# A change to a kernel

A Trainium2 kernel in raw Bass. Each change is traced through the code before it is run; then its result is given, and at the end why.

## The inputs

From the reference program:

~~~python
D_MODEL = 1024
BATCH = 1
SEQ = 512
DEPTH = 2
GRID_W = 64
CTX_LEN = 256
F32 = jnp.float32
EPS = 1e-6
NEG = -1e30
N_MOD = 9
FFN_RESIDUAL = 0.5
D_FF = 256 * math.ceil(8 * D_MODEL / 3 / 256)
HEAD_DIM = 64
A_Q_HEADS = D_MODEL // (2 * HEAD_DIM)
A_KV_HEADS = max(1, A_Q_HEADS // 4)
WINDOW = 128
BLOCK = 128
ROPE_BASE = 10000.0
R_DIM = 64
R_HEADS = D_MODEL // (2 * R_DIM)
R_CHUNK = 128
R_MIN_EXP = 5.0
A_Q_W = A_Q_HEADS * HEAD_DIM
A_KV_W = A_KV_HEADS * HEAD_DIM
R_W = R_HEADS * R_DIM
Q_WIDTHS = (A_Q_W, R_W, R_W)
KV_WIDTHS = (A_KV_W, A_KV_W, R_W, R_W)
Q_SIDE = sum(Q_WIDTHS)
IN_W = Q_SIDE + sum(KV_WIDTHS)
MIX_W = A_Q_W + R_W
HY_EMB = 33
HY_ORDER = 64
HY_SHORT = 3
HY_MAX_DECAY = math.log(1e-2) / 0.3
HY_MIN_DECAY = math.log(1e-2) / 1.5
N_EVEN = (DEPTH + 1) // 2
N_ODD = DEPTH // 2
kernel_name = 'hybrid_swa_retention_hyena_prefix_dit'
_drawn_inputs = setup_inputs
def setup_inputs(seed: int = 0) -> dict:
    key = jax.random.key(seed)
    ks = iter(jax.random.split(key, 32))
    D = D_MODEL
    def nrm(shape, s):
        return jax.random.normal(next(ks), shape, F32) * s
    expo = jnp.arange(R_HEADS, dtype=F32) + R_MIN_EXP
    decay0 = jnp.log(2.0 ** expo - 1.0)
    return {
        'x': nrm((BATCH, SEQ, D), 1.0),
        'c': nrm((BATCH, D), 1.0),
        'ctx': nrm((BATCH, CTX_LEN, D), 1.0),
        'c_ctx': nrm((D,), 1.0),
        'w_mod': nrm((DEPTH, D, N_MOD * D), 0.5 * D ** -0.5),
        'b_mod': nrm((DEPTH, N_MOD * D), 0.02),
        'norm_pre': 1.0 + nrm((DEPTH, 3, D), 0.02),
        'norm_post': 1.0 + nrm((DEPTH, 3, D), 0.02),
        'ffn_gate': nrm((DEPTH, 2, D, D_FF), D ** -0.5),
        'ffn_up': nrm((DEPTH, 2, D, D_FF), D ** -0.5),
        'ffn_down': nrm((DEPTH, 2, D_FF, D), D_FF ** -0.5),
        'mix_w_in': nrm((N_EVEN, D, IN_W), D ** -0.5),
        'attn_sink': nrm((N_EVEN, A_Q_HEADS), 0.5),
        'ret_decay': decay0 + nrm((N_EVEN, 2, R_HEADS), 0.1),
        'mix_w_out': nrm((N_EVEN, MIX_W, D), MIX_W ** -0.5),
        'hy_w_in': nrm((N_ODD, D, 3 * D), D ** -0.5),
        'hy_b_in': nrm((N_ODD, 3 * D), 0.02),
        'hy_short_w': nrm((N_ODD, HY_SHORT, 3 * D), HY_SHORT ** -0.5),
        'hy_short_b': nrm((N_ODD, 3 * D), 0.02),
        'hy_f0': nrm((N_ODD, HY_EMB, HY_ORDER), HY_EMB ** -0.5),
        'hy_fb0': nrm((N_ODD, HY_ORDER), 0.1),
        'hy_f1': nrm((N_ODD, HY_ORDER, HY_ORDER), HY_ORDER ** -0.5),
        'hy_fb1': nrm((N_ODD, HY_ORDER), 0.1),
        'hy_f2': nrm((N_ODD, HY_ORDER, HY_ORDER), HY_ORDER ** -0.5),
        'hy_fb2': nrm((N_ODD, HY_ORDER), 0.1),
        'hy_f3': nrm((N_ODD, HY_ORDER, 2 * D), 0.05 * HY_ORDER ** -0.5),
        'hy_freq': 1.0 + nrm((N_ODD, HY_ORDER), 0.02),
        'hy_bias': nrm((N_ODD, D), 1.0),
        'hy_w_out': nrm((N_ODD, D, D), D ** -0.5),
    }
def setup_inputs(seed=0):
    import zlib
    import numpy as np
    out = dict(_drawn_inputs(seed))
    spreads = {}
    factors = {'norm_pre': 3.172,
     'norm_post': 5.307,
     'attn_sink': 64.0,
     'hy_b_in': 6.024,
     'hy_short_b': 5.597,
     'hy_fb0': 4.56,
     'hy_fb1': 4.791,
     'hy_fb2': 2.941,
     'hy_freq': 8.0}
    for name, (base, spread) in spreads.items():
        noise = np.random.default_rng([zlib.crc32(name.encode()), seed]).standard_normal(out[name].shape)
        drawn = base * np.exp(spread * noise) if base else spread * noise
        out[name] = jnp.asarray(drawn.astype(out[name].dtype))
    for name, factor in factors.items():
        out[name] = (out[name] * factor).astype(out[name].dtype)
    return out
~~~

## The kernel

This version passes the check below. Parts that the changes do not touch are left out, as marked.

~~~python
from contextlib import ExitStack
import math
import numpy as np
import concourse.bass as bass
from concourse import mybir
F32 = mybir.dt.float32
F32R = mybir.dt.float32r
ALU = mybir.AluOpType
ACT = mybir.ActivationFunctionType
AX = mybir.AxisListType
P = 128
D = 1024
KT = D // P
SEQ = 512
CTX = 256
ALL = SEQ + CTX
D_FF = 2816
FT = D_FF // P
HALF_TILES = (12, 10)
HEAD = 64
HEADS = 8
EPS = 1e-6
NEG = -1e30
QK_SCALE = HEAD ** -0.5
RING = 4
BANKS = 4
IN_TILES = 22
MASK_W = 3 * P
HB = 256
POS_TILES = 8
HID = 64
EMB = 33
PAIRS = 8
PARTS = 12
# ... lines 35 to 41 stand in the diff
WITH_CTX = AK + AV + RV + RK
ROTATED = [t for t in FIRST if t in AK + AQ + RQ]
FIRST_CTX = FIRST.index(AK[0])
FIRST_SPLITS = [()] + [(n + 3,) for n in range(1, len(FIRST) - 1)] + [()]
KEY_TILES = ALL // P
PAIRS_QK = HEADS // 2 * (SEQ // P)
CHUNKS = SEQ // P
def make_slots():
    slots = [("rot", [t], SEQ) for t in RQ[3:]]
    for (a, b), rows, ctx in ((RK[0:2], "rot", "keys"), (RK[2:4], "rot", "keys"), (RV[0:2], "val", "val_ctx"), (RV[2:4], "val", "val_ctx")):
        slots += [(rows, [a], SEQ), (ctx, [a, b], CTX), (rows, [b], SEQ)]
    return slots + [("gate", [t], SEQ) for t in RG[1:]]
SLOTS = make_slots()
LAST_SLOT = {t: s for s, (_, ts, _) in enumerate(SLOTS) for t in ts}
FIRST_SLOT = {t: s for s, (_, ts, _) in reversed(list(enumerate(SLOTS))) for t in ts}
SLOT_START = {s: t for t, s in FIRST_SLOT.items()}
PARTIAL = [s for s, (_, ts, _) in enumerate(SLOTS) if LAST_SLOT[ts[-1]] > s]
ROT_SLOTS = [s for s, (kind, _, _) in enumerate(SLOTS) if kind == "rot"]
VAL_SLOTS = [s for s, (kind, _, _) in enumerate(SLOTS) if kind in ("val", "val_ctx")]
COPY_SLOTS = [s for s, (kind, _, _) in enumerate(SLOTS) if kind != "rot"]
ALL_ROT, ALL_VAL = len(ROTATED) + len(ROT_SLOTS), 1 + len(VAL_SLOTS)
HC_DONE = len(PARTIAL)
TURN_AT = [5, 6, 7, 8, 10, 12, 14, 16]
FORWARD_AT = 17
CONV_PARTS = ((0, 0), (0, 1), (1, 0), (1, 1))
def hy_block(n):
    return divmod(n, 2) if n < 16 else (n - 16, 2)
def rot_index(s):
    return len(ROTATED) + ROT_SLOTS.index(s)
def val_index(s):
    return 1 + VAL_SLOTS.index(s)
def window(p):
    t, n = divmod(p, 4)
    lo, hi = max(n - 1, 0), min(n + 2, SEQ // P)
    return t, n, lo, hi, (hi - lo) * P + CTX
def stepped(eng, n, body, unrolled=False):
    body(0, False)
    if unrolled:
        for i in range(1, n - 1):
            body(i, False)
    elif n > 2:
        with eng.Fori(1, n - 1) as i:
            body(i, False)
    body(n - 1, True)
class Stage:
    def __init__(self, src, blocks, cols, mods=None):
        self.src, self.blocks, self.cols, self.mods = src, blocks, cols, mods
        self.first = 0
        self.unrolled = False
        self.quad = False
        self.following = None
class Mods:
    def __init__(self, first, layer, v, steps, who=0, other=None):
        self.first, self.layer, self.v, self.steps, self.who, self.other = first, layer, v, steps, who, other or {}
    def at(self, i):
        if isinstance(i, int) and i in self.other:
            v, who = self.other[i]
            return v, who
        return self.v + i, self.who
def build(nc, io):
    stages = []
    def stage(name, src, blocks, cols, mods=None):
        s = Stage(src, blocks, cols, mods)
        s.first = stages[-1][1].first + stages[-1][1].blocks if stages else 0
# ... lines 106 to 123 stand in the diff
    hy_out = stage("hy_out", io["hy_out"], KT, 1024)
    ffns.append([stage("gu", io["gate_up"][3, 0:24], 24, 1024),
                 stage("dn", io["down_a"][3], 16, 768),
                 stage("gu", io["gate_up"][3, 24:44], 20, 1024),
                 stage("dn", io["down_b"][3], 16, 640)])
    total_blocks = stages[-1][1].first + stages[-1][1].blocks
    for s, following in ((mix_out, ffns[2][0]), (ffns[2][3], ffns[3][0]), (ffns[3][3], hy_in), (hy_out, ffns[4][0])):
        s.following, following.quad = following, True
        s.unrolled = True
    def cols_of(b):
        return next(s.cols for _, s in stages if s.first <= b < s.first + s.blocks)
    with ExitStack() as ctx:
        def sb(name, shape, dt=F32):
            return ctx.enter_context(nc.sbuf_tensor(name, shape, dt))
        def sem(name):
            return ctx.enter_context(nc.semaphore(name))
        with ExitStack() as r:
            taper = r.enter_context(nc.sbuf_tensor("taper", [P, 4, 2, 512], F32))
            pos = r.enter_context(nc.sbuf_tensor("pos", [P, 512], F32))
            hid_w = r.enter_context(nc.sbuf_tensor("hid_w", [P, 3, P], F32))
            hid = r.enter_context(nc.sbuf_tensor("hid", [P, 512], F32))
            hid_arg_t = r.enter_context(nc.sbuf_tensor("hid_arg_t", [P, 512], F32))
            turns = r.enter_context(nc.sbuf_tensor("turns", [P, 512], F32))
            c_wide = r.enter_context(nc.sbuf_tensor("c_wide", [P, KT, 32], F32))
        with ExitStack() as r:
            h_hi = r.enter_context(nc.sbuf_tensor("h_hi", [P, KT, SEQ], F32R))
            h_lo = r.enter_context(nc.sbuf_tensor("h_lo", [P, KT, SEQ], F32R))
        filt = sb("filt", [P, 3, 4, 512])
        term = sb("term", [P, 2, 1024])
        x = sb("x", [P, KT, SEQ])
        raw = sb("raw", [P, RING, 1024])
        with ExitStack() as r:
            w_hi = r.enter_context(nc.sbuf_tensor("w_hi", [P, RING, 1024], F32R))
        spare_hi = sb("spare_hi", [P, RING, 1024])
        with ExitStack() as r:
            w_lo = r.enter_context(nc.sbuf_tensor("w_lo", [P, RING, 1024], F32R))
        spare_lo = sb("spare_lo", [P, RING, 1024])
        idle_hi, idle_lo = (v[:, 0:2, :].rearrange("p b c -> p (b c)") for v in (spare_hi, spare_lo))
        mod = sb("mod", [P, 2, NMOD, 2, KT])
        gain_in = sb("gain_in", [P, 2, 3, 2, KT])
        gain_out = sb("gain_out", [P, 2, 3, 2, KT])
        b_mod = sb("b_mod", [P, 2, NMOD, KT])
        g_pre = sb("g_pre", [P, 2, 3, KT])
        g_post = sb("g_post", [P, 2, 3, KT])
        c_cols = sb("c_cols", [P, KT, 2])
        mod_cols = sb("mod_cols", [P, KT])
        ident = sb("ident", [P, P])
        ones = sb("ones", [P, P])
        eps = sb("eps", [P, 1])
        prod = sb("prod", [P, 2, SEQ])
        square = sb("square", [P, 2, SEQ])
        sumsq = sb("sumsq", [P, SEQ])
        rms = sb("rms", [P, 4])
        rinv = sb("rinv", [P, 4])
# ... lines 178 to 375 left out
        def _(sp):
# ... lines 377 to 399 left out
            def run_stage(s):
                first = s.first
                def step(i, last):
                    for j in range(4):
                        load_block(first + 4 * i + j, j, first, s.src[4 * i + j])
                    if s is ffns[0][0] and isinstance(i, int) and not last:
                        store_filter()
                if s.blocks % 4 == 0:
                    stepped(sp, s.blocks // 4, step)
                else:
                    for b in range(s.blocks):
                        load_block(first + b, b, first, s.src[b])
            for ss in ffns[0:2]:
# ... lines 413 to 416 left out
            for ss in ffns[2:4]:
# ... lines 418 to 422 left out
            for s in ffns[4]:
# ... lines 424 to 429 left out
        def _(pe):
# ... lines 431 to 481 left out
            def side_by_side(blocks):
                if blocks == 2:
# ... lines 484 to 492 left out
            def gate_up(s, T, beside=lambda i: None, paired_done=lambda: None):
# ... lines 494 to 496 left out
                def step(i, last):
                    paired = isinstance(i, int) and i == 0
# ... lines 499 to 527 left out
                stepped(pe, s.blocks // 4, step, s.unrolled)
                at["p"] += s.blocks
                at["f"] += s.blocks // 2
            def down(s, T, tiles, beside=lambda i: None, bank_of_sums=None):
# ... lines 532 to 534 left out
                def step(i, last):
                    for dd in range(2):
                        bank = DOWN_BANK[dd]
                        if dd or not isinstance(i, int) or i:
# ... lines 539 to 559 left out
                stepped(pe, s.blocks // 4, step, s.unrolled)
                at["p"] += s.blocks // 2
# ... lines 562 to 620 left out
            def ffn(ss, T):
                at["h"] += KT
                gate_up(ss[0], T)
                down(ss[1], T, HALF_TILES[0])
                gate_up(ss[2], T)
# ... lines 626 to 631 left out
            def first_ffns():
                sx, sc = ffns[0:2]
                at["h"] += KT
                def ctx_norm(i):
                    if not isinstance(i, int):
# ... lines 637 to 641 left out
                gate_up(sx[0], SEQ, ctx_norm, lambda: pe.wait_ge(filt_ready, PARTS))
                down(sx[1], SEQ, HALF_TILES[0])
                keep_busy(8)
                gate_up(sx[2], SEQ)
# ... lines 646 to 651 left out
                gate_up(sc[0], CTX, beside)
                norm_sums(SEQ, 0, CTX_STAT)
                def spread(i):
                    if isinstance(i, int) and i == 0:
                        norm_spread(SEQ)
                down(sc[1], CTX, HALF_TILES[0], spread)
                gate_up(sc[2], CTX)
# ... lines 659 to 923 left out
            def project(s, d0=0, ready=None):
                for d in range(d0, s.blocks):
# ... lines 926 to 942 left out
            ffn(ffns[2], SEQ)
            ffn(ffns[3], SEQ)
# ... lines 945 to 1022 left out
            ffn(ffns[4], SEQ)
        @block.scalar
        def _(act):
# ... lines 1026 to 1044 left out
            def gate_up(s, T, beside=lambda i, j: None):
                b0, p0, f0 = s.first, at["p"], at["f"]
                def step(i, last):
                    for j in range(2):
                        if s.quad and isinstance(i, int) and i == 0:
# ... lines 1050 to 1060 left out
                stepped(act, s.blocks // 4, step, s.unrolled)
                at["p"] += s.blocks
                at["f"] += s.blocks // 2
# ... lines 1064 to 1083 left out
            def down(s, T, final, beside=lambda i, j: None, gain=None, far=False):
# ... lines 1085 to 1107 left out
                stepped(act, s.blocks // 4, step, s.unrolled)
                at["p"] += s.blocks // 2
# ... lines 1110 to 1140 left out
            def first_ffns():
                sx, sc = ffns[0:2]
                def ctx_norm(i, j):
                    if isinstance(i, int) and (i, j) == (0, 1):
                        norm(CTX, True)
                def ctx_row(i, dd):
                    if isinstance(i, int) and (i, dd) == (0, 0):
                        act.wait_ge(c_ctx_row_loaded, 16)
                        act.activation(c_ctx_row, c_ctx_row, ACT.Silu).then_inc(c_ready, 1)
                gate_up(sx[0], SEQ, ctx_norm)
                down(sx[1], SEQ, False, ctx_row)
                gate_up(sx[2], SEQ)
# ... lines 1153 to 1164 left out
                gate_up(sc[0], CTX, square_out)
# ... lines 1166 to 1168 left out
                gate_up(sc[2], CTX)
# ... lines 1170 to 1175 left out
            def ffn(ss, T, layer, i, who):
                adaln_in(T, layer, i, who, h_hi)
                act.activation(warm[:, :], eps[:, :], ACT.Silu)
                gate_up(ss[0], T)
                def row_again(i, dd):
                    if ss is ffns[2] and isinstance(i, int) and (i, dd) == (0, 0):
# ... lines 1182 to 1184 left out
                gate_up(ss[2], T)
# ... lines 1186 to 1431 left out
            ffn(ffns[2], SEQ, 0, 2, 0)
            ffn(ffns[3], SEQ, 1, 0, 0)
# ... lines 1434 to 1478 left out
                    if d == 0:
                        act.wait_ge(yf_ready, 4)
                    act.activation(h_hi[:, d, :], u_t[:, d, :], ACT.Copy).then_inc(g_hi_ready, 1)
            hyena()
            project(hy_out, gain_out[:, 1, 1, 0, :])
            fused_norm(hy_out)
            ffn(ffns[4], SEQ, 1, 2, 0)
        @block.vector
        def _(dve):
            at = {"p": 0, "f": 0, "norm": 0, "xr": 0, "pre": 0, "step": 0, "z": 3, "fused": 0}
            pending = None
            dve.memset(ones[:, :], 1.0).then_inc(zeroed, 1)
            dve.memset(eps[:, :], EPS).then_inc(zeroed, 1)
            dve.memset(c_wide[:], 0.0).then_inc(zeroed, 1)
            dve.sem_inc(lo_split, RING)
            dve.sem_inc(result_read, BANKS)
            def split_lo(b0, i, cols):
                slot = b0 % RING
                dve.wait_ge(hi_split, b0 + 4 * i + 1)
                ins = dve.tensor_tensor(w_lo[:, slot, 0:cols], raw[:, slot, 0:cols], w_hi[:, slot, 0:cols].bitcast(F32),
                                        ALU.subtract)
                ins.then_inc(lo_split, 1)
            def ahead(s, i, rel, last):
                if last and s.first + 4 * i + rel >= total_blocks:
                    return
                cols = cols_of(s.first + 4 * i + rel) if last else s.cols
                split_lo(s.first + rel, i, cols)
            def mod_copy(g):
                dve.wait_ge(mod_used, RING + 8 * g + 8)
                dve.tensor_copy(mod_row[:, :], psum[:, MODP, 0:256]).then_inc(mod_row_ready, 1)
            def mod_finish(g, layer, v):
                dve.wait_ge(mod_turned, g + 1)
                turned = psum[:, MODT, 0:256].rearrange("p (h j c) -> p c j h", h=2, j=4)
                for who in range(2):
                    dst = mod[:, layer, bass.ds(v, 1), who, :].rearrange("p o (j h) -> p (o j) h", h=2)
                    bias = b_mod[:, layer, bass.ds(v, 1), :].rearrange("p o (j h) -> p (o j) h", h=2)
                    ins = dve.tensor_tensor(dst, turned[:, who], bias, ALU.add)
                ins.then_inc(mod_ready, 1)
            def mod_add(g, who, ks):
                row = c_ctx_row if who else c_row[:]
                if who:
                    dve.wait_ge(c_ready, 3)
                for k in ks:
                    dve.wait_ge(mod_landed[k % RING], 16 * (2 * g + k // RING + 1))
                    if k == 0 and (not isinstance(g, int) or g > 2):
                        dve.wait_ge(mod_ready, g)
                    src = mod_raw[:, k % RING, :]
                    dve.scalar_tensor_tensor(src, src, 1.0, row, ALU.mult, ALU.mult,
                                             accum_out=mod_cols[:, k:k + 1]).then_inc(mod_used, 1)
            def mod_keep(mods, i):
                v, who = mods.at(i)
                dve.wait_ge(mod_used, KT * (mods.first + i) + RING + KT)
                dve.tensor_tensor(mod[:, mods.layer, bass.ds(v, 1), who, :], mod_cols[:].rearrange("p (o k) -> p o k", o=1),
                                  b_mod[:, mods.layer, bass.ds(v, 1), :], ALU.add).then_inc(mod_ready, 1)
# ... lines 1533 to 1539 stand in the diff
                    pending = None
# ... lines 1541 to 1547 stand in the diff
                    q, half = divmod(n, 2)
                    c, t = divmod(q, 4)
                    dve.wait_ge(taps_sum, n + 1)
                    dve.wait_ge(taper_landed[q % 4], 16 * (q // 4 + 1))
                    dve.tensor_tensor(taps[c][:, 4 * half + t, :], psum[:, 2 * (q % 2) + half, :], taper[:, q % 4, half, :],
                                      ALU.mult).then_inc(taps_ready, 1)
            def make_part(n):
                c, d, ri = n // 6, n // 2 % 3, n % 2
                dve.wait_ge(part_sum, n + 1)
                dve.wait_ge(odd_ready, n + 1)
                if c:
                    dve.wait_ge(filt_stored[d], 16)
                even, odd = psum[:, 2 * ri, :], odd_part[:, n % 4, :]
                dve.tensor_tensor(made[:, d, 2 * ri, :], even, odd, ALU.add)
                if ri == 0:
                    ins = dve.tensor_tensor(made[:, d, 1, :], even, odd, ALU.subtract)
                else:
                    ins = dve.scalar_tensor_tensor(made[:, d, 3, :], even, -1.0, odd, ALU.mult, ALU.add)
                ins.then_inc(filt_ready, 1)
            def gain_pre(layer, i):
                dve.wait_ge(mod_ready, MODS_FOR[layer, i, SCALE])
                for who in range(2 if (layer, i) < (0, 2) else 1):
                    ins = dve.scalar_tensor_tensor(gain_in[:, layer, i, who, :], mod[:, layer, 3 * i + SCALE, who, :], 1.0,
                                                   g_pre[:, layer, i, :], ALU.add, ALU.mult)
                ins.then_inc(dve_step, 1)
            def gain_post(layer, i, w):
                dve.wait_ge(mod_ready, MODS_FOR[layer, i, GATE])
                for who in range(2 if (layer, i) < (0, 1) else 1):
                    ins = dve.scalar_tensor_tensor(gain_out[:, layer, i, who, :], mod[:, layer, 3 * i + GATE, who, :], w,
                                                   g_post[:, layer, i, :], ALU.mult, ALU.mult)
                ins.then_inc(dve_step, 1)
            def hidden(layer):
                two_pi = 2.0 * math.pi
                c1 = 6.28125
                c2 = float((np.float32(two_pi - c1).view(np.uint32) & np.uint32(0xFFFFF000)).view(np.float32))
                c3 = two_pi - c1 - c2
                magic = 1.5 * 2 ** 23
                edge = float(np.nextafter(np.float32(math.pi), np.float32(0)))
                a, k = hid_arg_t, turns[:, :]
                dve.wait_ge(hid_sum, layer + 1)
                seq(dve.tensor_scalar(a[:, :], psum[:, 0, :], fb[:, layer:layer + 1], fb[:, 3:4],
                                      ALU.add, ALU.mult))
                seq(dve.tensor_scalar(k, a[:, :], 1.0 / two_pi, magic, ALU.mult, ALU.add))
                seq(dve.tensor_scalar(k, k, magic, None, ALU.subtract))
                for c in (c1, c2, c3):
                    seq(dve.scalar_tensor_tensor(a[:, :], k, -c, a[:, :], ALU.mult, ALU.add))
                dve.tensor_scalar(a[:, :], a[:, :], -edge, edge, ALU.max, ALU.min).then_inc(hid_arg, 1)
            def gate_up(s, T, beside=lambda i, j: None):
                nonlocal pending
                b0, p0, f0 = s.first, at["p"], at["f"]
                def step(i, last):
                    for j in range(2):
                        if s.quad and isinstance(i, int) and i == 0:
                            ahead(s, i, 4 + j, last)
                        else:
                            ahead(s, i, 2 * j + 2, last)
                            ahead(s, i, 2 * j + 3, last)
                        bank = (p0 + 2 * j + 1) % 4
                        dve.wait_ge(block_done, RING + b0 + 4 * i + 2 * j + 2)
                        dve.wait_ge(silu_ready, f0 + 2 * i + j + 1)
                        ins = dve.tensor_tensor(prod[:, j, 0:T], psum[:, bank, 0:T], silu[:, j, 0:T], ALU.mult)
                        ins.then_inc(result_read, 2)
                        dve.wait_ge(act_hi_ready, f0 + 2 * i + j + 1)
                        dve.wait_ge(result_read, BANKS + p0 + 4 * i + 2 * j + 2)
                        fl = bass.ds(2 * i + j, 1)
                        dve.tensor_tensor(act_lo[:, fl, 0:T], prod[:, j:j + 1, 0:T], act_hi[:, fl, 0:T].bitcast(F32),
                                          ALU.subtract).then_inc(act_ready, 1)
                        mods_of(s, i, j)
                        beside(i, j)
# ... lines 1617 to 1623 stand in the diff
                if d == 0:
                    dve.tensor_copy(sumsq[:, 0:T], square[:, 0, 0:T]).then_inc(square_used, 1)
                    return
                dve.tensor_tensor(sumsq[:, 0:T], sumsq[:, 0:T], square[:, d % 2, 0:T], ALU.add).then_inc(square_used, 1)
            def gained(s, d, gain):
                sum2, sum3, cross, slots = gain_buffers(s)
                g0 = GAIN_OPS * at["fused"]
                dve.scalar_tensor_tensor(cross if d else sum2, y[:, d, :], gain[:, d:d + 1], x[:, d, :],
                                         ALU.mult, ALU.mult).then_inc(gain_sums, 1)
                if 0 < d < KT - 1:
                    dve.wait_ge(gained_ready, KT * at["fused"] + d + 1)
                    if d > 1:
                        dve.wait_ge(gain_sums, g0 + 3 * d - 2)
                    dve.tensor_tensor(sum3, sum3, slots[d % 2], ALU.add).then_inc(gain_sums, 1)
                    dve.wait_ge(gain_sums, g0 + 3 * d - 1)
                    dve.tensor_tensor(sum2, sum2, cross, ALU.add).then_inc(gain_sums, 1)
            def fused_norm(s, gain, layer, i):
                n, f, s0, xr, c0 = at["norm"], at["fused"], at["step"], at["xr"], KT * at["pre"]
                t0, t1, t2 = small[:, 3, :], small[:, 4, :], small[:, 5, :]
                split_lo(s.following.first + 3, 0, 1024)
                norm_root(SEQ)
                dve.wait_ge(gain_summed, f + 1)
                seq(dve.tensor_tensor(t0, sums_in(GAIN_STAT, 4, 4), rinv[:, :], ALU.mult))
                seq(dve.scalar_tensor_tensor(t1, sums_in(GAIN_STAT, 4), 2.0, t0, ALU.mult, ALU.add))
                seq(dve.scalar_tensor_tensor(t2, t1, 1.0 / D, rinv[:, :], ALU.mult, ALU.mult))
                dve.tensor_tensor(kept_ms, kept_ms, t2, ALU.add).then_inc(ms_ready, 1)
                s0 = at["step"]
                def scaled(d):
                    dve.tensor_tensor(square[:, d % 2, :], y[:, d, :], psum[:, RBC, :], ALU.mult).then_inc(dve_step, 1)
                dve.wait_ge(rms2_ready, f + 1)
                dve.reciprocal(rinv2, rms2).then_inc(rinv2_ready, 1)
                dve.wait_ge(rinv2_ready, f + 1)
                dve.tensor_copy(wide2, rinv2.unsqueeze(2).to_broadcast([P, 4, P])).then_inc(wide2_ready, 1)
                dve.wait_ge(rbc_ready, n + 1)
                scaled(0)
                for d in range(KT):
                    dve.wait_ge(dve_step, s0 + d + 1)
                    dve.scalar_tensor_tensor(x[:, d, :], square[:, d % 2, :], gain[:, d:d + 1], x[:, d, :],
                                             ALU.mult, ALU.add).then_inc(x_ready, 1)
                    if d + 1 < KT:
                        if d:
                            dve.wait_ge(x_ready, xr + d)
                        scaled(d + 1)
                    if d == 0:
                        dve.wait_ge(rbc2_ready, f + 1)
                    dve.wait_ge(x_ready, xr + d + 1)
                    dve.tensor_tensor(prod[:, d % 2, :], x[:, d, :], psum[:, RBC2, :], ALU.mult).then_inc(norm_ready, 1)
                    if d:
                        low(d - 1, c0)
                low(KT - 1, c0)
                at["step"] += KT
                at["xr"] += KT
                at["pre"] += 1
                at["fused"] += 1
            def low(e, c0):
                dve.wait_ge(h_hi_ready, c0 + e + 1)
                dve.wait_ge(full_ready, c0 + e + 1)
                dve.tensor_tensor(h_lo[:, e, :], full[:, e % 2, :], h_hi[:, e, :].bitcast(F32), ALU.subtract).then_inc(h_ready, 1)
            def far_ahead(s, d):
                for b in range(s.first + 2 * d + 4, s.first + 2 * d + 6):
                    split_lo(b, 0, cols_of(b))
            def down(s, T, final, beside=lambda i, j: None, gain=None, middle=lambda: None, far=False):
                nonlocal pending
                b0, p0, n0 = s.first, at["p"], KT * at["norm"]
                if final and not far:
                    dve.memset(sumsq[:, 0:T], 0.0).then_inc(zeroed, 1)
                    at["z"] = at["z"] + 1
                    dve.wait_ge(zeroed, at["z"])
                def step(i, last):
                    for dd in range(2):
                        if not far or (i, dd) == (0, 0):
                            ahead(s, i, 2 * dd + 2, last)
                            ahead(s, i, 2 * dd + 3, last)
                        if s.following and last and dd == 1:
                            split_lo(s.following.first + 2, 0, 1024)
                        bank = DOWN_BANK[dd]
                        dve.wait_ge(block_done, RING + b0 + 4 * i + 2 * dd + 2)
                        dst = y[:, bass.ds(2 * i + dd, 1), 0:T]
                        src = psum[:, bank:bank + 1, 0:T]
                        if not final:
                            dve.tensor_copy(dst, src).then_inc(result_read, 1)
                        else:
                            ins = dve.tensor_tensor(dst, src, dst, ALU.add)
                            ins.then_inc(result_read, 1)
                            n = n0 + 2 * i + dd
                            if far and (i, dd) != (3, 1):
                                far_ahead(s, n - n0)
                            if not far and not (last and dd):
                                dve.wait_ge(square_ready, n + 1)
                                dve.wait_ge(square_used, n)
                                dve.tensor_tensor(sumsq[:, 0:T], sumsq[:, 0:T], square[:, dd, 0:T],
                                                  ALU.add).then_inc(square_used, 1)
                            if s.following:
                                dve.wait_ge(result_read, BANKS + p0 + 2 * i + dd + 1)
                                gained(s, 2 * i + dd, gain)
                            if s.following and (i, dd) == (2, 0):
                                middle()
                        mods_of(s, i, dd)
                        beside(i, dd)
                        if far and (i, dd) == (3, 1):
# ... lines 1724 to 1730 stand in the diff
                dve.wait_ge(rms_ready, n + 1)
                dve.reciprocal(rinv[:, 0:nt], rms[:, 0:nt]).then_inc(rinv_ready, 1)
                dve.wait_ge(rinv_ready, n + 1)
                dve.tensor_copy(wide[:, 0:nt, :], rinv[:, 0:nt].unsqueeze(2).to_broadcast([P, nt, P])).then_inc(wide_ready, 1)
                at["norm"] += 1
            def norm(T):
                norm_root(T)
                dve.wait_ge(rbc_ready, at["norm"])
            def adaln_in(src, T, hi, lo, rinv_all=None, beside=lambda d: None):
                if rinv_all is None:
                    rinv_all = psum[:, RBC, 0:T]
                for d in range(KT + 1):
                    beside(d)
                    adaln_tile(src, T, hi, lo, rinv_all, d)
                at["pre"] += 1
            def adaln_tile(src, T, hi, lo, rinv_all, d):
                c0 = KT * at["pre"]
                if d < KT:
                    out, in0 = prod[:, d % 2, 0:T], src[:, d, 0:T]
                    if rinv_all is kept_rinv:
                        out, in0 = (v.rearrange("p (t c) -> p t c", t=2) for v in (out, in0))
                    dve.tensor_tensor(out, in0, rinv_all, ALU.mult).then_inc(norm_ready, 1)
                if d >= 1:
                    e = d - 1
                    dve.wait_ge(h_hi_ready, c0 + e + 1)
                    dve.wait_ge(full_ready, c0 + e + 1)
                    dve.tensor_tensor(lo[:, e, 0:T], full[:, e % 2, 0:T], hi[:, e, 0:T].bitcast(F32),
                                      ALU.subtract).then_inc(h_ready, 1)
            def adaln_out(dst, T, layer, i, who):
                s0, xr = at["step"], at["xr"]
                hold = [full[:, 0, 0:T], full[:, 1, 0:T], prod[:, 0, 0:T]]
                for d in range(KT + 1):
                    if d < KT:
                        if d >= 3:
                            dve.wait_ge(x_ready, xr + d - 2)
                        dve.tensor_tensor(hold[d % 3], y[:, d, 0:T], psum[:, RBC, 0:T], ALU.mult).then_inc(dve_step, 1)
                    if d:
                        e = d - 1
                        dve.wait_ge(dve_step, s0 + e + 1)
                        dve.scalar_tensor_tensor(dst[:, e, 0:T], hold[e % 3],
                                                 gain_out[:, layer, i, who, e:e + 1], dst[:, e, 0:T],
                                                 ALU.mult, ALU.add).then_inc(x_ready, 1)
                at["step"] += KT
                at["xr"] += KT
            def gains(post, pre):
                if post:
                    gain_post(*post)
                    dve.sem_inc(gain_ready, 1)
                    at["step"] += 1
                if pre:
                    gain_pre(*pre)
                    at["step"] += 1
                dve.wait_ge(dve_step, at["step"])
            def ffn(ss, T, layer, i, who, src, pre=None):
                gate_up(ss[0], T)
                down(ss[1], T, False)
                if ss is ffns[2]:
                    dve.wait_ge(c_ready, 4)
                gate_up(ss[2], T)
# ... lines 1790 to 1812 left out
            def first_ffns():
                sx, sc = ffns[0:2]
                dve.wait_ge(c_ready, 2)
                def ctx_norm(i, j):
                    if not isinstance(i, int):
# ... lines 1818 to 1823 left out
                gate_up(sx[0], SEQ, ctx_norm)
                down(sx[1], SEQ, False)
                gate_up(sx[2], SEQ)
# ... lines 1827 to 1847 left out
                gate_up(sc[0], CTX, x_out)
# ... lines 1849 to 1852 left out
                def keep_rinv(i, dd):
                    if isinstance(i, int) and i == 0 and dd == 1:
# ... lines 1855 to 1857 left out
                gate_up(sc[2], CTX)
# ... lines 1859 to 2217 left out
            ffn(ffns[2], SEQ, 0, 2, 0, x, (1, 0))
            ffn(ffns[3], SEQ, 1, 0, 0, x, (1, 1))
# ... lines 2220 to 2240 left out
                def gate(n):
                    dve.wait_ge(back_ready, n + 1)
                    if n >= 2:
                        dve.wait_ge(g_ready, n - 1)
                    seq(dve.scalar_tensor_tensor(square[:, n % 2, :], u_t[:, n, :], hy_bias[:, n:n + 1], psum[:, n, :],
                                                 ALU.mult, ALU.add))
                    dve.tensor_tensor(u_t[:, n, :], square[:, n % 2, :], x0[:, n, :], ALU.mult).then_inc(g_ready, 1)
                def split_g(tiles):
                    for d in tiles:
                        dve.wait_ge(g_hi_ready, d + 1)
                        dve.tensor_tensor(h_lo[:, d, :], u_t[:, d, :], h_hi[:, d, :].bitcast(F32), ALU.subtract).then_inc(g_split, 1)
                dve.wait_ge(u_t_ready, KT)
                dve.wait_ge(uf_ready, 8)
                for i, part in CONV_PARTS:
                    spectra_of(0, i, part)
                dve.wait_ge(uf_ready, 16)
                for i, part in CONV_PARTS[:3]:
                    spectra_of(1, i, part)
                for t in range(4):
                    gate(t)
                spectra_of(1, *CONV_PARTS[3])
                split_g(range(4))
                gate(4)
                gate(5)
                gate(6)
                split_g((4,))
                gate(7)
                split_g((5,))
                split_lo(hy_out.first, 0, 1024)
                split_g((6,))
                split_lo(hy_out.first + 1, 0, 1024)
                split_g((7,))
            hyena()
            mixer_out(hy_out, 1)
            ffn(ffns[4], SEQ, 1, 2, 0, x)
        @block.gpsimd
        def _(pool):
            def load_mod(g, layer, v, rows=True):
                for k in range(KT):
                    pool.wait_ge(mod_used, KT * g + k + 1)
                    src = io["w_rows"][layer, v, k] if rows else io["w_mod"][v, k]
                    pool.dma_start(mod_raw[:, k % RING, :], src).then_inc(mod_landed[k % RING], 16)
            def load_mods(g, layer, v0, v1, rows=True):
                with pool.Fori(v0, v1) as v:
                    load_mod(g - v0 + v, layer, v, rows)
            def swap(r0, r1):
                for r in range(r0, r1):
                    pool.wait_ge(z_copied, r + 1)
                    if r >= 2:
                        pool.wait_ge(roped, r - 1)
                    for part in range(4):
                        dst, src = slice(32 * part, 32 * part + 32), slice(32 * (part ^ 1), 32 * (part ^ 1) + 32)
                        pool.dma_start(square[dst, r % 2, :], full[src, r % 2, :]).then_inc(swap_landed[r % 2], 16)
            load_mods(0, 0, 0, 2, False)
# ... lines 2295 to 2302 stand in the diff
            pool.dma_start(rope[:], io["rope"][:, 2:4]).then_inc(rope_landed, 16)
            pool.dma_start(mask[:], io["mask"]).then_inc(side_loaded, 16)
            pool.dma_start(ramps[:], io["ramps"]).then_inc(side_loaded, 16)
            swap(0, 3)
            pool.wait_ge(roped, 3)
            pool.dma_start(rope[:], io["rope"][:, 0:2]).then_inc(rope_landed, 16)
            swap(3, len(ROTATED))
            pool.wait_ge(roped, len(ROTATED))
            pool.dma_start(rope[:], io["rope"][:, 2:4]).then_inc(rope_landed, 16)
            swap(len(ROTATED), ALL_ROT)
            pool.wait_ge(oval_ready, HEADS // 2)
            pool.dma_start(c_row[:], io["c_rows"][0]).then_inc(c_row_again, 16)
            pool.wait_ge(x_ready, 24)
            load_mods(12, 1, 0, NMOD)
            pool.wait_ge(mod_used, RING + 21 * KT)
            pool.wait_ge(block_done, RING + hy_in.first)
            pool.wait_ge(x_ready, 40)
            pool.dma_start(hy_cols[:, 0, :], io["hy_b_in"]).then_inc(side_loaded, 16)
            pool.dma_start(hy_cols[:, 1:4, :], io["hy_short_w"]).then_inc(side_loaded, 16)
            pool.dma_start(hy_cols[:, 4, :], io["hy_short_b"]).then_inc(side_loaded, 16)
            pool.dma_start(hy_bias[:, :], io["hy_bias"]).then_inc(side_loaded, 16)
            pool.memset(zp[:], 0.0).then_inc(padded, 1)
            pool.dma_start(dft[:], io["dft"]).then_inc(waves_loaded, 16)
            pool.dma_start(idft[:], io["idft"]).then_inc(waves_loaded, 16)
            pool.wait_ge(block_done, RING + hy_in.first + 24)
            for c in range(2):
                for d in (1, 0, 2):
                    pool.wait_ge(filt_stored[d], 32)
                    pool.dma_start(filters[c][d], filt_dram[c][:, d]).then_inc(filt_loaded[c][d], 16)
    return nc
def constants():
    t = {}
    t["ident"] = np.eye(P, dtype=np.float32)
    half = HEAD // 2
    grid_w = 64
    pos = np.arange(SEQ)
    row, col = (pos // grid_w).astype(np.float32), (pos % grid_w).astype(np.float32)
    nf = HEAD // 4
    inv = (np.float32(10000.0) ** (-np.arange(nf, dtype=np.float32) / nf)).astype(np.float32)
    ang_a = np.concatenate([row[:, None] * inv, col[:, None] * inv], -1).astype(np.float32)
    inv_r = (np.float32(10000.0) ** (-np.linspace(0.0, 1.0, half, dtype=np.float32))).astype(np.float32)
    ang_r = (pos.astype(np.float32)[:, None] * inv_r).astype(np.float32)
    rope = np.zeros((P, 4, SEQ), np.float32)
    for n, ang in enumerate((ang_a, ang_r)):
        rope[:, 2 * n] = np.tile(np.cos(ang).T, (4, 1))
        rope[:, 2 * n + 1] = np.tile(np.sin(ang).T, (4, 1)) * np.where(np.arange(P) % HEAD < half, -1.0, 1.0)[:, None]
    t["rope"] = rope
    q, k = np.arange(P)[:, None], np.arange(3 * P)[None]
    t["mask"] = np.where(np.abs(k - P - q) <= P, 0.0, NEG).astype(np.float32)
    i = np.arange(P, dtype=np.float32)
    t["ramps"] = np.concatenate([i[None] - i[:, None], np.broadcast_to(np.stack([i + 1, i - P])[:, None], (2, P, P)).transpose(1, 0, 2).reshape(P, 2 * P),
                                 np.stack([P - 1 - i, -i], -1)], 1).astype(np.float32)
    two = np.zeros((P, P), np.float32)
    two[:HEAD, :HEAD] = 1.0
# ... lines 2357 to 2393 left out
def layout(inp):
# ... lines 2395 to 2405 left out
    gu, da, db = [], [], []
    for l in range(2):
        for j in range(2):
            pair = np.stack([tiles(a["ffn_gate"][l, j]), tiles(a["ffn_up"][l, j])], 1)
            gu.append(pair.reshape(2 * FT, P, D))
# ... lines 2411 to 2414 left out
    o["gate_up"], o["down_a"], o["down_b"] = np.stack(gu), np.stack(da), np.stack(db)
# ... lines 2416 to 2439 left out
    io = {k: nc.dram_tensor(f"in_{k}", v.shape, mybir.dt.from_np(v.dtype), kind="ExternalInput").ap()
          for k, v in arrays.items()}
# ... lines 2442 to 2446 left out
~~~

## The check

Each version is built for the chip and then run in the instruction-level simulator with its race detector on. The run must end, and the outputs must be finite and agree with the reference within bounds. A version can fail by a data race, a semaphore race, a deadlock, NaN or inf, wrong values, a read of memory that it has not written, or a refusal by the build. The simulator fills memory that was never written with NaN and refuses most reads of bytes that still belong to an earlier tile.

## Change 1, to the kernel above

~~~diff
--- before.py
+++ after.py
@@ -35,7 +35,7 @@
 NMOD = 9
 SHIFT, SCALE, GATE = range(3)
 MODS_FOR = {(0, 0, SCALE): 2, (0, 0, GATE): 12, (0, 1, SCALE): 12, (0, 1, GATE): 12, (0, 2, SCALE): 12, (0, 2, GATE): 12,
-            (1, 0, SCALE): 17, (1, 0, GATE): 21, (1, 1, SCALE): 21, (1, 1, GATE): 21, (1, 2, SCALE): 21, (1, 2, GATE): 21}
+            (1, 0, SCALE): 16, (1, 0, GATE): 21, (1, 1, SCALE): 21, (1, 1, GATE): 21, (1, 2, SCALE): 21, (1, 2, GATE): 21}
 AK, AV, AQ, RV, RK, RQ, RG = [12], [13], [0, 1, 2, 3], [18, 19, 20, 21], [14, 15, 16, 17], [4, 5, 6, 7], [8, 9, 10, 11]
 FIRST = RQ[:3] + RG[:1] + AQ + AK + AV
 ORDER = FIRST + RQ[3:] + RK + RV + RG[1:]
@@ -106,18 +106,18 @@
         stages.append((name, s))
         return s
     ffns = []
-    for which, half0, down0 in [(0, Mods(2, 0, 2, 6), Mods(8, 0, 2, 4, 1, {3: (8, 0)})), (0, None, None)]:
+    for which, half0, half1 in [(0, Mods(2, 0, 2, 6), Mods(8, 0, 1, 4, 1, {0: (8, 0)})), (0, None, None)]:
         ffns.append([stage("gu", io["gate_up"][which, 0:24], 24, 1024, half0),
-                     stage("dn", io["down_a"][which], 16, 768, down0),
-                     stage("gu", io["gate_up"][which, 24:44], 20, 1024),
+                     stage("dn", io["down_a"][which], 16, 768),
+                     stage("gu", io["gate_up"][which, 24:44], 20, 1024, half1),
                      stage("dn", io["down_b"][which], 16, 640)])
     for s in (ffns[0][3], ffns[1][0], ffns[1][3]):
         s.unrolled = True
     mix_in = stage("mix_in", io["mix_in"], IN_TILES, 1024)
     mix_out = stage("mix_out", io["mix_out"], KT, 1024)
-    for which, (half0, half1, down0) in [(1, (None, Mods(12, 1, 0, 5), None)), (2, (None, None, Mods(17, 1, 5, 4)))]:
+    for which, half0, half1 in [(1, None, Mods(12, 1, 0, 4)), (2, Mods(16, 1, 4, 5), None)]:
         ffns.append([stage("gu", io["gate_up"][which, 0:24], 24, 1024, half0),
-                     stage("dn", io["down_a"][which], 16, 768, down0),
+                     stage("dn", io["down_a"][which], 16, 768),
                      stage("gu", io["gate_up"][which, 24:44], 20, 1024, half1),
                      stage("dn", io["down_b"][which], 16, 640)])
     hy_in = stage("hy_in", io["hy_in"], 24, 1024)
@@ -1533,7 +1533,7 @@
             def keep_before(s, i):
                 nonlocal pending
                 if not isinstance(i, int) or i:
-                    if s.mods:
+                    if s.mods and (not isinstance(i, int) or i <= s.mods.steps):
                         mod_keep(s.mods, i - 1)
                 elif pending:
                     mod_keep(pending, pending.steps - 1)
@@ -1541,7 +1541,7 @@
             def mods_of(s, i, j):
                 if not j:
                     keep_before(s, i)
-                if s.mods:
+                if s.mods and (not isinstance(i, int) or i < s.mods.steps):
                     mod_add(s.mods.first + i, s.mods.at(i)[1], range(4 * j, 4 * j + 4))
             def make_taps(some):
                 for n in some:
@@ -1617,7 +1617,7 @@
                 stepped(dve, s.blocks // 4, step, s.unrolled)
                 at["p"] += s.blocks
                 at["f"] += s.blocks // 2
-                pending = s.mods
+                pending = s.mods if s.mods and s.mods.steps == s.blocks // 4 else None
             def add_square(n, T, d):
                 dve.wait_ge(square_ready, n + 1)
                 dve.wait_ge(square_used, n)
@@ -1724,7 +1724,7 @@
                             far_ahead(s, KT - 1)
                 stepped(dve, s.blocks // 4, step, s.unrolled)
                 at["p"] += s.blocks // 2
-                pending = s.mods
+                pending = None
             def norm_root(T, wide=rinv_wide):
                 n = at["norm"]
                 nt = T // P
@@ -2295,8 +2295,8 @@
             load_mods(2, 0, 2, 8)
             pool.wait_ge(rbc_ready, 2)
             pool.dma_start(c_ctx_row, io["c_rows"][1]).then_inc(c_ctx_row_loaded, 16)
-            load_mods(8, 0, 2, 5)
-            load_mod(11, 0, 8)
+            load_mod(8, 0, 8)
+            load_mods(9, 0, 2, 5)
             pool.wait_ge(block_done, RING + mix_in.first)
             pool.wait_ge(mod_used, RING + 12 * KT)
             pool.dma_start(head_ones[:], io["head_ones"]).then_inc(ones_landed, 16)
~~~

### Trace

**Step 1. The hunks in order.**
- `MODS_FOR[1, 0, SCALE]` goes from 17 to 16, a threshold on `mod_ready`.
- The first stage loop moves the second modulation group from the first down stage (16 blocks) to the second gate_up stage (20 blocks). It becomes `Mods(8, 0, 1, 4, 1, {0: (8, 0)})`.
- The second stage loop moves `Mods(12, 1, 0, 5)` to `Mods(12, 1, 0, 4)` on `ffns[2][2]`, and `Mods(17, 1, 5, 4)` to `Mods(16, 1, 4, 5)` on `ffns[3][0]`.
- `keep_before` and `mods_of` gain guards on integer `i` against `steps`.
- `pending` after gate_up becomes conditional, and after down it becomes `None`.
- The gpsimd queue loads group 8 from v=8 first, then groups 9 to 11 from v=2 to 4.
- Buffers touched: `mod_raw`, `mod_cols`, `mod`. Semaphores: `mod_landed`, `mod_used`, `mod_ready`.

**Step 2. Loads against groups.** `load_mod(8, 0, 8)` fetches v=8 as g=8. `load_mods(9, 0, 2, 5)` calls `load_mod(g - v0 + v, ...)`, so v=2 gives 9-2+2 = 9, v=3 gives 10 and v=4 gives 11. The later `load_mods(12, 1, 0, NMOD)` gives g=12 to 20 for v=0 to 8. On the vector side, `ffns[2][2]` takes g=12 to 15 with v=0 to 3, and `ffns[3][0]` takes g=16 to 20 with v=4 to 8. The rows agree.

**Step 3. Landing and slot counts.** `mod_add` waits on `mod_landed[k % RING]` for `16 * (2 * g + k // RING + 1)`. For g=8, k=0 that is 16*17 = 272, and for k=4 it is 288. Each group puts two loads into each of the four slots, so the order of groups alone decides this, and g still runs 8, 9, 10, 11. Each slot has its own semaphore with one load in flight at a time, because the load waits for `mod_used` at `KT * g + k + 1`. The Trainium skill says a DMA's data has landed only at the full count of 16, and these thresholds are whole multiples of it.

**Step 4. The hand-over from `ffns[0][0]`.** That stage has 24 blocks, hence 6 steps, and `Mods(2, 0, 2, 6)` has `steps` 6. Integer i=0 adds g=2, the loop trips 1 to 4 add g=3 to 6, and i=5 adds g=7. Afterwards `pending` is kept, since 6 == 24 // 4. In the down stage `s.mods` is None. At i=0 `keep_before` takes `elif pending:` and stores g=7, v=2+5=7, bringing `mod_ready` to 8. The down stage then clears `pending`. Nothing is lost here.

**Step 5. Does `c_ctx_row` exist before g=9?** Groups 9 to 11 use `who` 1, and `mod_add` waits for `c_ready` 3. The scalar engine raises it in `ctx_row`, during `down(sx[1], SEQ, False, ctx_row)`, which precedes `gate_up(sx[2], SEQ)`. That activation waits for `c_ctx_row_loaded`, and the gpsimd queue issues that load before groups 8 to 11. The ordering holds.

**Step 6. The adds in `ffns[0][2]`.** There are 20 blocks, so 5 steps. The stages marked `unrolled` are `ffns[0][3]`, `ffns[1][0]`, `ffns[1][3]` and four later ones; `ffns[0][2]` is not among them. `stepped` therefore runs `body(0, False)` with an integer, `eng.Fori(1, n - 1)` over register values 1, 2, 3, and `body(4, True)`.
- i=0: `s.mods.at(0)` is an integer found in `other`, giving (8, 0). The add uses `c_row` on g=8, which holds v=8.
- Register trips 1 to 3: g=9, 10, 11 with `who` 1.
- i=4: `4 < 4` is false, so nothing is added.

The adds are right.

**Step 7. The keeps in `ffns[0][2]`.** `keep_before` at integer i=0 finds `pending` None and keeps nothing. The keep of g=8 falls at the next step, where i is the loop register:
- `mod_keep(s.mods, i - 1)` is built once for the loop body.
- It calls `v, who = mods.at(i)` with a register expression.
- `at` tests `if isinstance(i, int) and i in self.other`. This is false, so it returns `self.v + i, self.who`.

On trip 1 the expression is worth 0, so the target is v = 1+0 = 1 and `who` = 1. Group 8's result, which belongs in `mod[:, 0, 8, 0, :]`, is written to `mod[:, 0, 1, 1, :]` with the bias of v=1. Trips 2 and 3 store g=9 at v=2 and g=10 at v=3, and i=4 passes `i <= s.mods.steps` and stores g=11 with `at(3)`, v=4, `who` 1. Those three are right.

In the version before, the exception was `{3: (8, 0)}` on a 4-step stage. Its keep came through `pending.steps - 1` = 3, an integer, so the exception was found. Moving it to index 0 puts its keep inside the rolled loop, where it can never be found.

**Step 8. Does anything else write `mod[:, 0, 8, 0, :]`?** The printed writers are `mod_finish` and `mod_keep`. The printed loads give g=0 and 1 to v=0 and 1. Groups 2 to 7 go to v=2 to 7, and groups from 12 on go to layer 1. The printed vector memsets cover `ones`, `eps`, `c_wide` and `sumsq`. `mod` is allocated after `spare_lo`, outside the spans that the earlier closed `ExitStack` blocks share. So no printed line writes v=8, `who` 0 of layer 0.

**Step 9. Who reads it?** `gain_post(0, 2, w)` reads `mod[:, layer, 3 * i + GATE, who, :]`, which is index 3*2+2 = 8, with `who` 0 only. It waits for `mod_ready` 12. That count is reached, because the misdirected keep still increments it, so no wait exposes the fault. The gain buffer `gain_out[:, 0, 2, 0, :]` gets the unwritten fill, NaN, and the residual update of `ffns[2]` spreads it into `x`.

**Step 10. Does the stray write break something earlier?** `mod[:, 0, 1, 1, :]` is the context scale of sublayer 0. `gain_pre(0, 0)` reads it at `mod_ready` 2 on the same vector queue; its call site is left out. The rolled loop needs no further synchronisation than before.

**Step 11. The remaining places.** `ffns[2][2]` has 5 steps with `steps` 4: adds at 0 to 3, keeps at 1 to 4, ending with `mod_ready` 16, which is the new threshold. `ffns[3][0]` has 6 steps with `steps` 5: adds at 0 to 4 and keeps at 1 to 5, giving 21. Neither has exceptions in `other`. `dve.wait_ge(c_ready, 4)` stands before `gate_up(ss[2], T)`, so `c_row` has been reloaded in time. No deadlock appears.

**Step 12. Weighing.** The certain fault is the keep of group 8 at a register index. The gate of layer 0's last sublayer is never stored, and all semaphore counts still agree, so the run should proceed until `gain_post(0, 2)` takes in NaN from unwritten `mod`. The bytes are in bounds and belong to no earlier tile, so the forecast is NaN rather than a refused read.

Verdict before the run: it produces NaN or inf (chance of passing: 4 in 100).

### Result

The version read memory that it had not written, or went out of bounds.

~~~text
RuntimeError: Attempt to read data for sbuf tensor mod (id: 23) accessed memory that's uninitialized
~~~

## Trying a fix

Steps 7 to 9 found it: the unwritten part of `mod` is `mod[:, 0, 8, 0, :]`, likely read by `gain_post(0, 2, w)`. Exception 0 needs an integer at both its add and its keep; index 3 would break the add, so `ffns[0][2]` has to be unrolled.

~~~diff
--- before.py
+++ after.py
@@ -112,5 +112,5 @@
                      stage("gu", io["gate_up"][which, 24:44], 20, 1024, half1),
                      stage("dn", io["down_b"][which], 16, 640)])
-    for s in (ffns[0][3], ffns[1][0], ffns[1][3]):
+    for s in (ffns[0][2], ffns[0][3], ffns[1][0], ffns[1][3]):
         s.unrolled = True
     mix_in = stage("mix_in", io["mix_in"], IN_TILES, 1024)
~~~

With integer steps, the keep at i=1 calls `at(0)` and stores group 8 at v=8, `who` 0; groups 9 to 11 still go to v=2 to 4, and `mod_ready` still reaches 12. The tensor, scalar and vector queues unroll together with unchanged counts. The risk lies in left-out code that tests for an integer, or in a buffer shared with `c_ctx_row` beyond the old down stage. `ffns[1][0]` already unrolls this way, so passing is likely. Chance of passing: 80 in 100.

The patched version passed the check.

The run confirms that unrolling `ffns[0][2]` removes the refused read; the patched version was not run on a chip. The patch cures the fault and keeps the change, giving up the rolled middle loop of that stage in three queues. "has to be unrolled" is too strong: keeping each group of this stage at the end of its own step, after its last add, instead of one step later, would let `at(0)` see an integer in the rolled form too (not run). That `gain_post` made the read stays likely.

## Why change 1 failed

The rule comes from the code: `if isinstance(i, int) and i in self.other` can find an exception only through a Python integer, and the add and its delayed keep each look it up. Before the change the stage's last step held the exception, and its keep went through `pending.steps - 1`, an integer. By the code a chip is harmed too (not run): the gate is never stored there and `gain_out` takes whatever bytes lie in `mod`.

The trace in hindsight. The fault was found, but the predicted symptom was wrong. Step 7 decided it, and steps 8 and 9 correctly led to the slice that nothing writes and to its likely reader.

Step 12 is wrong on the symptom: "the forecast is NaN rather than a refused read", and so is its run that proceeds until `gain_post(0, 2)` "takes in NaN". The simulator refuses a read of uninitialized `mod` outright. Step 9's "gets the unwritten fill, NaN, and the residual update of `ffns[2]` spreads it into `x`" fails with it, since the run stopped at the read.

The counts 272, 288, 8, 16 and 21 recount correctly. Step 10's order rests on a call site left out. The trace named no second fault, and the patched version, which differs only in the unrolled list, showed none.

To carry over. When a per-step exception looked up by a Python integer moves to another index, check for both the add and the delayed keep whether the index is an integer or a loop register. A wait that still reaches its count does not show that the right slice was written.
